# A change to a kernel

A Trainium2 kernel in raw Bass. Each change is traced through the code before it is run; then its result is given, and at the end why.

## The inputs

From the reference program:

~~~python
D_MODEL = 1024
BATCH = 1
SEQ = 256
DEPTH = 2
CHUNK = 64
EPS = 1e-6
LRU_WIDTH = D_MODEL
LRU_BLOCKS = 16
LRU_BLOCK_DIM = LRU_WIDTH // LRU_BLOCKS
LRU_CONV = 4
LRU_C = 8.0
RET_QK_DIM = 256
RET_V_DIM = 512
RET_HEADS = D_MODEL // RET_QK_DIM
RET_QK = RET_HEADS * RET_QK_DIM
RET_V = RET_HEADS * RET_V_DIM
ROPE_BASE = 10000.0
SC_WIDTH = D_MODEL
SC_CONV = 3
D_FF = 2816
SPLIT_SIZES = (LRU_WIDTH, LRU_WIDTH, RET_QK, RET_QK, RET_V, RET_V,
               SC_WIDTH, SC_WIDTH, SC_WIDTH, 3 * D_MODEL)
MIX_IN = sum(SPLIT_SIZES)
DEPTH_2 = 1
HEAD_DIM = 64
N_HEADS_A = 8
N_KV_A = 2
GROUP_A = N_HEADS_A // N_KV_A
WINDOW_A = 128
N_HEADS_B = 8
DILATED_PATTERNS = ((128, 1), (512, 4), (2048, 16))
WIDTH_A = N_HEADS_A * HEAD_DIM
WIDTH_B = N_HEADS_B * HEAD_DIM
D_MIX = WIDTH_A + WIDTH_B
KV_WIDTH_A = N_KV_A * HEAD_DIM
D_IN_PROJ = WIDTH_A + 2 * KV_WIDTH_A + 3 * WIDTH_B
N_BIAS_HEADS = N_HEADS_A + N_HEADS_B
NUM_BUCKETS = 32
MAX_DISTANCE = 1024
D_FF_2 = 4 * D_MODEL
def setup_inputs(seed=0):
    out = dict(first_inputs(seed))
    for name, value in second_inputs(seed + 1).items():
        if name != "x":
            out[name + "_2"] = value
    return out
def setup_inputs(seed=0):
    import zlib
    import numpy as np
    out = dict(_drawn_inputs(seed))
    spreads = {}
    factors = {'lru_b_a': 8.0,
     'lru_b_x': 8.0,
     'ffn2_pre_g': 3.499,
     'ffn2_post_g': 4.916,
     'g_pre_mix_2': 3.913,
     'sink_a_2': 8.0,
     'g_out_a_2': 33.301,
     'g_out_b_2': 34.359,
     'g_post_mix_2': 17.157,
     'g_pre_mlp_2': 20.73,
     'g_post_mlp_2': 26.655,
     'b_ple_gate_2': 38.738,
     'g_post_ple_2': 36.418}
    for name, (base, spread) in spreads.items():
        noise = np.random.default_rng([zlib.crc32(name.encode()), seed]).standard_normal(out[name].shape)
        drawn = base * np.exp(spread * noise) if base else spread * noise
        out[name] = __import__('jax').numpy.asarray(drawn.astype(out[name].dtype))
    for name, factor in factors.items():
        out[name] = (out[name] * factor).astype(out[name].dtype)
    return out
~~~

## The kernel

This version passes the check below. Parts that the changes do not touch are left out, as marked.

~~~python
from contextlib import ExitStack
import numpy as np
import concourse.bass as bass
from concourse import mybir
F32 = mybir.dt.float32
F32R = mybir.dt.float32r
I32 = mybir.dt.int32
ALU = mybir.AluOpType
ACT = mybir.ActivationFunctionType
AX_X = mybir.AxisListType.X
ds = bass.ds
P = 128
S = 256
D = 1024
DEPTH = 2
# ... lines 16 to 21 left out
KD = D // P
# ... lines 23 to 45 left out
V_CW, V_CB, V_BA, V_BX, V_LAM, V_SW, NV = 0, 4, 5, 6, 7, 8, 11
NVEC = DEPTH * NV
B0 = DEPTH * SLOTS
# ... lines 49 to 63 left out
for _l in range(DEPTH):
# ... lines 65 to 75 left out
for _l in range(DEPTH):
# ... lines 77 to 111 left out
    def __init__(self, sem, per, primed=0):
        self.sem, self.per, self.primed = sem, per, primed
    def at(self, l, k):
        return l * self.per + (self.primed + k)
class Chain:
    def __init__(self, eng, sem):
        self.eng, self.sem, self.n = eng, sem, 0
    def done(self, ins):
        ins.then_inc(self.sem, 1)
        self.n += 1
        self.eng.wait_ge(self.sem, self.n)
# ... lines 123 to 146 left out
def build(nc, t, out, scratch):
    ctx = ExitStack()
    with ctx:
# ... lines 150 to 153 left out
        def signal(name, per, primed=0):
# ... lines 155 to 159 left out
        u = sb("u", [P, 2, KD, S], F32R)
# ... lines 161 to 163 left out
        with ExitStack() as shared:
            a0 = shared.enter_context(nc.sbuf_tensor("a0", [P, 8 * (S + 3)], F32))
# ... lines 166 to 168 left out
        a1, a2, a4, a5 = (sb(f"a{i}", [P, 2048]) for i in (1, 2, 4, 5))
        act2 = sb("act2", [P, 2, 512])
# ... lines 171 to 178 left out
        vec = sb("vec", [P, KD, NVEC])
        small = sb("small", [P, 64])
        inv_freq = sb("inv_freq", [P, 1])
        minus_half = sb("minus_half", [P, KD])
        sink = sb("sink", [P, 8])
        soft = sb("soft", [P, 5, KD])
        rates = sb("rates", [P, 2, KD])
        ps = ctx.enter_context(nc.psum_tensor("ps", [P, 8, 512], F32))
        def tiles(a):
            return a[:, 0:2048].rearrange("p (k n) -> p k n", n=S)
        def by_token(a):
            return a[:, 0:2048].rearrange("p (t n) -> p t n", t=TT)
        rows, bias_rows = a1[0:32, D:2 * D], a0[0:32, 0:D]
        angle = probs[:, :, :].rearrange("p a n -> p (a n)")[:, 0:2 * S].rearrange("p (r n) -> p r n", r=2)
        xa_pad = a0[:, :].rearrange("p (k n) -> p k n", n=S + 3)
        prod_pad = a0[:, 0:8 * (S + 2)].rearrange("p (k n) -> p k n", n=S + 2)
        ple = a0[:, 0:TT * D].rearrange("p (t n) -> p t n", t=TT)
        attn_rows, v_attn = by_token(a5), a0[:, 0:1280].rearrange("p (t n) -> p t n", t=TT)
# ... lines 197 to 203 stand in the diff
        onehot, allowed = bias_rows[0:32, 0:REL], bias_rows[0:NHEAD, 512:512 + REL]
        rel = bias_rows[0:NHEAD, 0:REL]
        table = small[0:32, 32:32 + NHEAD]
        attn_ss, attn_ms, attn_rs = small[:, 32:40], small[:, 40:44], small[:, 52:56]
        post_ss, post_ms, post_rs = small[:, 48:52], small[:, 12:14], small[:, 14:16]
        ret_ss, ret_ms, ret_rs = small[:, 16:18], small[:, 18:20], small[:, 20:22]
        def flat(a):
            return a.rearrange("p k n -> p (k n)")
        h_parts = [(flat(h_hi[:, 8 * i:8 * i + 8, :]), flat(h_lo[:, 8 * i:8 * i + 8, :])) for i in range(2)]
        def parts(n):
            if n in ASIDE:
                return h_parts[0 if ASIDE[n] == G_GATE else 1]
            if n in LENT:
# ... lines 217 to 226 left out
        def col_sum(j):
            return act2[:, j % 2, :].rearrange("p (a n) -> p a n", a=2)
# ... lines 229 to 267 left out
        lru_w_loaded = signal("lru_w_loaded", 4 * 16)
        xa_ready = signal("xa_ready", 4)
        xc_ready = signal("xc_ready", KD)
        lru_gates = signal("lru_gates", KD)
        lru_acts = signal("lru_acts", KD)
        gated_x = signal("gated_x", KD, 2)
# ... lines 274 to 304 left out
        vec_loaded = [sem(f"vec_loaded{i}") for i in range(2)]
# ... lines 306 to 329 left out
        for l in range(DEPTH):
            for which, base in ((0, l * SLOTS), (1, l * SLOTS + FFN2)):
                w_in, w_o = w_ffn_in[which], w_ffn_out[which]
                for p in range(FFN_PAIRS):
                    n = base + (2 * p if p < FIRST_PAIRS else FFN_IN2 + 2 * (p - FIRST_PAIRS))
                    for part in range(2):
                        c = p * SLOTC + part * D_FF
                        SOURCE[n + part] = w_in[:, l * KD:l * KD + KD, c:c + SLOTC]
# ... lines 338 to 342 left out
            for name, count in STAGES:
                for j in range(count):
                    n = l * SLOTS + AT[name] + j
                    if name in V_HALF:
                        c = MC["v"] + D * V_HALF[name]
                        src = w_mix_in[:, l * KD + 2 * j:l * KD + 2 * j + 2, c:c + D]
                    elif name in ROW_FORM:
                        per, ks = ROW_FORM[name], 4 * ROW_FORM[name]
                        w, c0, k0 = (w_mix_in, MC[name], KD * l) if name in MC else (w_out[name], 0, ks * l)
                        k, c = k0 + 4 * (j % per), c0 + 512 * (j // per)
                        src = w[:, k:k + 4, c:c + 512]
                    elif name in MC:
                        src = w_mix_in[:, l * KD:l * KD + KD, MC[name] + SLOTC * j:MC[name] + SLOTC * (j + 1)]
                    else:
                        src = w_out[name][:, l * KD + 2 * j:l * KD + 2 * j + 2, :]
# ... lines 358 to 363 left out
        for part in range(2):
# ... lines 365 to 372 left out
        def row_bank(g, q):
            return ps[:, q if g == G_UP else 4 + q, :]
        def turned(g, tt, half):
            return ps[:, 4 + 2 * tt + half, :]
        def third_rows(g, tt):
            return act2[:, 0 if g % 3 == 2 else 1, S * tt:S * tt + S]
        def plain_gate(l, which, p):
            return p == 0 or p == 1 and 3 * l + 2 * which in THREE_HEADS
        def band(h):
            return (a1 if h % BANDS < 5 else a2)[:, (h % 5) * BIASW:(h % 5 + 1) * BIASW]
        def attended(h, tt):
            return ps[:, 6 + h // 4 % 2, S * tt + 64 * (h % 4):S * tt + 64 * (h % 4) + 64]
        def wide_halves(bank):
            return [ps[:, bank:bank + 2, S * i:S * i + S] for i in range(2)]
# ... lines 387 to 399 stand in the diff
            return slice(512 * (q % 2), 512 * (q % 2) + 512)
        block = ctx.enter_context(nc.Block())
        @block.sync
        def _(sp):
            for tt in range(TT):
                sp.dma_start(x[:, tt, :], t["x"].rearrange("b (t p) d -> p (b t) d", p=P)[:, tt, :]).then_inc(x_loaded[tt], 16)
            for i, n in enumerate(ORDER):
                src = SOURCE[n]
                if i == 0:
                    for part, loaded in ((0, first_half_loaded), (1, raw_loaded[0])):
                        sp.dma_start(raw[0][:, 1024 * part:1024 * part + 1024].rearrange("p (k n) -> p k n", n=SLOTC),
                                     src[:, 4 * part:4 * part + 4, :]).then_inc(loaded, 16)
                    continue
                if i >= RAW:
# ... lines 414 to 422 left out
        def _(pool):
            own = Chain(pool, pool_own)
            def until(sig, count):
                pool.wait_ge(sig, count)
# ... lines 427 to 444 left out
                    until(x_ready.sem, x_ready.at(g, 4))
                pool.dma_start(gain_row[:, :], after).then_inc(gain_loaded.sem, 16)
                if before is not None:
                    until(pre_scaled.sem, pre_scaled.at(g, 4))
                    pool.dma_start(pre_gain[:, :], before).then_inc(pre_gain_loaded.sem, 16)
            def gain_of(name, l):
                return bcast(t[name][ds(l, 1), :], D)
            def band_source(h):
                return bass.AP(tensor=scratch.tensor, offset=scratch.offset + h * 512, ap=[[1, P], [1, BIASW]])
            nc.gpsimd.memset(minus_half[:, :], -0.5).then_inc(halves_ready, 1)
            pool.wait_ge(halves_ready, 1)
            own.done(nc.gpsimd.memset(ident[:, :], 0.0))
            nc.gpsimd.affine_select(out=ident[:, :], in_=ident[:, :], compare_op=ALU.not_equal, fill=1.0,
# ... lines 458 to 464 stand in the diff
            for l in range(DEPTH):
                gains(3 * l, gain_of("ffn1_post_g", l), gain_of("mix_pre_g", l))
                G = nc.gpsimd
                lam = of_layer(l)[:, :, V_LAM]
                lam3, z, w, w2, s = (soft[:, i, :] for i in range(5))
                until(vec_ready, 1)
                own.done(G.tensor_scalar(lam3, lam, -1.0, 0.0, ALU.mult, ALU.max))
                own.done(G.tensor_scalar(w, lam3, 2.0, None, ALU.mult))
                own.done(G.tensor_tensor(z, w, lam, ALU.add))
                pool.sem_inc(lam_ready.sem, 1)
                until(lam_exp.sem, lam_exp.at(l, 1))
                own.done(G.tensor_scalar(w, z, 2.0, None, ALU.add))
                own.done(G.tensor_tensor(w, w, w, ALU.mult))
                own.done(G.tensor_tensor(w, w, minus_half[:, :], ALU.pow))
                own.done(G.tensor_tensor(w, w, z, ALU.mult))
                own.done(G.tensor_tensor(w2, w, w, ALU.mult))
                own.done(G.tensor_scalar(s, w2, 1.0 / 17, None, ALU.mult))
                for odd in (15, 13, 11, 9, 7, 5, 3):
                    own.done(G.tensor_scalar(s, s, 1.0 / odd, None, ALU.add))
                    own.done(G.tensor_tensor(s, s, w2, ALU.mult))
                own.done(G.tensor_scalar(s, s, 1.0, 8.0, ALU.add, ALU.mult))
                own.done(G.tensor_tensor(s, s, w, ALU.mult))
                own.done(G.tensor_scalar(lam3, lam3, 4.0, None, ALU.mult))
                own.done(G.tensor_tensor(rates[:, 0, :], s, lam3, ALU.add))
# ... lines 489 to 499 stand in the diff
                for h in range(HEADS):
                    until(ret_sum.sem, ret_sum.at(l, h + 1))
                    own.done(nc.gpsimd.tensor_scalar(ret_ms, ret_ss, 1.0 / HV, EPS, ALU.mult, ALU.add))
                    nc.gpsimd.tensor_tensor(ret_rs, ret_ms, minus_half[:, 0:2], ALU.pow).then_inc(ret_scale.sem, 1)
                boundary(3 * l + 2, 1.0)
                gains(3 * l + 2, gain_of("ffn2_post_g", l),
                      gain_of("ffn1_pre_g", l + 1) if l + 1 < DEPTH else gain_of("g_pre_mix_2", 0))
                if l == DEPTH - 1:
                    until(slot_used, ENTRY[3 * l + 2] + 3)
                    pool.dma_start(table, t["rel_bias_table_2"]).then_inc(consts_loaded, 16)
                    pool.dma_start(onehot, t["onehot"]).then_inc(consts_loaded, 16)
                    pool.dma_start(allowed, t["allowed"]).then_inc(consts_loaded, 16)
                    pool.wait_ge(rel_stored, 16)
# ... lines 513 to 517 left out
            for h in range(BANDS, NHEAD):
                pool.wait_ge(b["logits"], h - 9)
                loaded = b["bias_loaded0" if h % 2 == 0 else "bias_loaded1"]
                pool.dma_start(band(h), band_source(h)).then_inc(loaded, 16)
                pool.wait_ge(loaded, 16 * ((h - BANDS) // 2 + 1))
# ... lines 523 to 525 left out
            for kind in range(2):
# ... lines 527 to 533 left out
                if kind == 0:
                    pool.wait_ge(b["logits"], NHEAD)
                    pool.dma_start(a1[:, 0:2 * S].rearrange("p (t n) -> p t n", t=TT),
# ... lines 537 to 541 left out
            pool.dma_start(a2[:, 0:D], gain_of("b_ple_gate_2", 0)).then_inc(b["brow_loaded"], 16)
# ... lines 543 to 549 left out
        def _(act):
            A = nc.scalar.activation
            own = Chain(act, act_own)
            def head(n, only=None):
# ... lines 554 to 558 left out
                for c in range(2):
                    if only is None or only == c:
                        part = slice(c * size(n) // 2, (c + 1) * size(n) // 2)
# ... lines 562 to 568 left out
            def post_square(g, q, by):
# ... lines 570 to 573 left out
                A(a5[:, 512 * q:512 * q + 512], row_bank(g, q), ACT.Square, scale=D ** -0.5 / by,
                  accum_out=post_ss[:, q:q + 1]).then_inc(post_sum.sem, 1)
            def pre_squares(g, tt):
                for q in (2 * tt, 2 * tt + 1):
# ... lines 578 to 581 left out
                    A(a5[:, 512 * q:512 * q + 512], x[:, tt, halves(q)], ACT.Square, scale=D ** -0.5,
# ... lines 583 to 640 left out
            def silu(l, which, base, p):
# ... lines 642 to 645 left out
                if plain_gate(l, which, p):
                    A(act2[:, pair % 2, :], ps[:, 4 + 2 * p, :], ACT.Silu).then_inc(act_ready.sem, 1)
                else:
                    A(act2[:, pair % 2, :].rearrange("p (a n) -> p a n", a=2), wide_halves(0)[1], ACT.Copy)\
                     .then_inc(gate_low.sem, 1)
            def silu_of_sum(l, which, p):
                pair = FFN_PAIRS * which + p
                act.wait_ge(gate_summed.sem, gate_summed.at(l, pair + 1))
                A(act2[:, pair % 2, :], act2[:, pair % 2, :], ACT.Silu).then_inc(act_ready.sem, 1)
# ... lines 655 to 660 left out
            def feed_forward(l, which, base):
                for p in range(FFN_PAIRS):
# ... lines 663 to 675 left out
                    if which == 1 and l == DEPTH - 1 and p == 5:
# ... lines 677 to 696 left out
            def gelu(l, j):
                pair = slice(2 * j, 2 * j + 2)
                act.wait_ge(col_summed.sem, col_summed.at(l, col_index("ya", j) + 1))
                A(tiles(a2)[:, pair, :], tiles(a2)[:, pair, :], ACT.Gelu_apprx_tanh).then_inc(gelu_ready.sem, 1)
            def mixer(l):
                lv = of_layer(l)
                for name, count in STAGES:
                    for j in range(count):
                        n = l * SLOTS + AT[name] + j
                        m = AT[name] + j - MIX0
                        bank = (2 + j) % 4
                        pair = slice(2 * j, 2 * j + 2)
                        pv = ps[:, bank, :].rearrange("p (a n) -> p a n", a=2)
                        c = m - GATE0
                        if 0 <= c < KD:
                            act.wait_ge(lru_gates.sem, lru_gates.at(l, c + 1))
                            act.wait_ge(gated_x.sem, gated_x.at(l, c - 1))
# ... lines 714 to 723 stand in the diff
                            h = (m - 35) // 2
                            act.wait_ge(ret_turned.sem, ret_turned.at(l, h + 1))
                            for i in range(2):
                                A(h_hi[:, 4 * h + 2 * i:4 * h + 2 * i + 2, :], ret_bank(i).rearrange("p (k n) -> p k n", n=S),
                                  ACT.Copy).then_inc(ret_head.sem, 1)
                        if (name, j) in (("sc_out", 3), ("mix_out", 1)):
                            mix_heads(l, 0 if name == "sc_out" else 1)
                        if name == "g" and j % 2 == 1:
                            h = j // 2
                            act.wait_ge(ret_out.sem, ret_out.at(l, h + 1))
                            if h >= 1:
                                act.wait_ge(ret_scale.sem, ret_scale.at(l, h))
                            for tt in range(TT):
                                own.done(A(act2[:, 1, :], ps[:, 5 + tt, :], ACT.Square, accum_out=ret_ss[:, tt:tt + 1]))
# ... lines 738 to 751 left out
                        elif name == "ya":
                            A(tiles(a2)[:, pair, :], col_halves(j)[1], ACT.Copy).then_inc(col_low.sem, 1)
# ... lines 754 to 757 left out
                        elif name == "ga" and j % 2 == 1:
                            act.wait_ge(oa_ready.sem, oa_ready.at(l, 4))
                            for tt in range(TT):
                                A(columns_of(a5, j // 2, tt), half_bank(j // 2, tt), ACT.Sigmoid).then_inc(ga_ready.sem, 1)
                        elif name == "g" and j % 2 == 1:
# ... lines 763 to 765 left out
                            for tt in range(TT):
                                A(columns_of(a2, h % 2, tt), half_bank(h % 2, tt), ACT.Silu).then_inc(g_ready.sem, 1)
                        elif name == "sc":
                            A(tiles(a1)[:, pair, :], col_halves(j)[1], ACT.Copy).then_inc(col_low.sem, 1)
# ... lines 770 to 774 left out
                        elif name == "gb" and j % 2 == 1:
                            for tt in range(TT):
                                A(columns_of(a4, j // 2, tt), half_bank(j // 2, tt), ACT.Sigmoid).then_inc(gb_ready.sem, 1)
                        elif name == "gc" and j % 2 == 1:
                            for tt in range(TT):
                                act.wait_ge(ret_added.sem, ret_added.at(l, j + tt))
                                A(columns_of(a4, j // 2, tt), half_bank(j // 2, tt), ACT.Sigmoid).then_inc(gc_ready.sem, 1)
                        early(n)
                        if m == GATE0 + KD - 1:
                            act.wait_ge(lru_acts.sem, lru_acts.at(l, KD))
                            for k in range(KD):
                                ins = A(tiles(a5)[:, k, :], tiles(a5)[:, k, :], ACT.Exp, scale=rates[:, 1, k:k + 1])
                            ins.then_inc(decays_ready.sem, 1)
                        if m == GATE0 + KD + 1:
# ... lines 789 to 795 stand in the diff
               .then_inc(pos_loaded, 16)
            act.wait_ge(first_half_loaded, 16)
            head(0, 0)
            u_heads(0, 0)
            act.wait_ge(raw_loaded[0], 16)
            head(0, 1)
            u_heads(0, 1)
            head(1)
            head(2)
            head_copy(0, 0)
            head(3)
            head_copy(0, 1)
            head(4)
            for l in range(DEPTH):
# ... lines 810 to 852 left out
            for s in range(NHEAD):
# ... lines 854 to 861 left out
                for tt in range(TT):
                    c = 4 * (s % 2) + tt
                    A(act2[:, s % 2, S * tt:S * tt + S], act2[:, s % 2, S * tt:S * tt + S], ACT.Exp,
                      bias=small[:, 24 + c:25 + c], accum_out=probs[:, 0, 2 * s + tt:2 * s + tt + 1])\
                      .then_inc(b["exps"], 1)
                if s < 8:
                    for tt in range(TT):
                        c = 4 * (s % 2) + tt
                        A(probs[:, 1, 2 * s + tt:2 * s + tt + 1], sink[:, s:s + 1], ACT.Exp,
                          bias=small[:, 24 + c:25 + c]).then_inc(b["exps"], 1)
# ... lines 872 to 888 left out
            for part in range(2):
                for j in range(16 + part):
# ... lines 891 to 900 left out
                    if j < 8:
# ... lines 902 to 905 left out
                        if p < 2:
                            A(act2[:, p % 2, :], ps[:, 4 + p, :], ACT.Copy).then_inc(b["relu_low"], 1)
                        else:
                            A(act2[:, p % 2, :].rearrange("p (a n) -> p a n", a=2), wide_halves(2 * (p % 2))[1], ACT.Copy)\
# ... lines 910 to 918 left out
            for tt in range(TT):
                for q in (2 * tt, 2 * tt + 1):
                    act.wait_ge(b["gate_in"], q + 1)
                    A(a3[:, 512 * q:512 * q + 512], a3[:, 512 * q:512 * q + 512], ACT.Sigmoid).then_inc(b["gate_ready"], 1)
                for q in (2 * tt, 2 * tt + 1):
                    act.wait_ge(b["gated"], q + 1)
                    A(a5[:, 512 * q:512 * q + 512], a3[:, 512 * q:512 * q + 512], ACT.Square, scale=D ** -0.5,
                      accum_out=post_ss[:, q:q + 1]).then_inc(b["ple_sum"], 1)
        @block.vector
        def _(dve):
            V = nc.vector
            own = Chain(dve, dve_own)
            def rest(n, only=None):
                i = POS[n]
                for c in range(2):
                    if only is None or only == c:
                        part = slice(c * size(n) // 2, (c + 1) * size(n) // 2)
# ... lines 936 to 978 left out
            def u_rest(g, tt, half):
                dve.wait_ge(u_head.sem, u_head.at(g, 2 * tt + half + 1))
                ks, tok = slice(4 * half, 4 * half + 4), slice(P * tt, P * tt + P)
# ... lines 982 to 1038 left out
            def hidden(l, which, base, p):
# ... lines 1040 to 1044 left out
                if p == 0:
                    V.tensor_tensor(up, ps[:, 5, :], act2[:, pair % 2, :], ALU.mult).then_inc(mul_ready.sem, 1)
                else:
# ... lines 1048 to 1050 left out
                    V.tensor_tensor(up, up, act2[:, pair % 2, :], ALU.mult).then_inc(mul_ready.sem, 1)
                dve.wait_ge(mul_ready.sem, mul_ready.at(l, pair + 1))
                k = slice(2 * p, 2 * p + 2) if p < FIRST_PAIRS else slice(2 * (p - FIRST_PAIRS), 2 * (p - FIRST_PAIRS) + 2)
                split(mul2[:, pair % 2, :].rearrange("p (a n) -> p a n", a=2), h_hi[:, k, :], h_lo[:, k, :], h_ready.sem)
            def gate_sum(l, which, p):
                pair = FFN_PAIRS * which + p
                if not plain_gate(l, which, p):
                    dve.wait_ge(gate_low.sem, gate_low.at(l, pair + 1))
                    gate = act2[:, pair % 2, :].rearrange("p (a n) -> p a n", a=2)
# ... lines 1060 to 1068 left out
            ang, spins = a1[:, 0:S], a1[:, S:2 * S]
# ... lines 1070 to 1091 left out
            def feed_forward(l, which, base):
                own.restart()
                for p in range(FFN_PAIRS):
# ... lines 1095 to 1102 left out
                    if which == 1 and l == DEPTH - 1 and p == 4:
                        dve.wait_ge(rel_done, 1)
                        V.tensor_tensor(rel, ps[0:NHEAD, 4, 0:REL], allowed, ALU.add).then_inc(rel_ready, 1)
                    if p == FIRST_PAIRS - 1:
                        for r in range(FIRST_PAIRS):
                            ahead(base + 2 * FIRST_PAIRS + r)
                            if which == 1 and l == DEPTH - 1 and r == 4:
                                dve.wait_ge(rel_stored, 16)
                            early(base + 2 * FIRST_PAIRS + r)
                            if which == 0 and l == 0 and r == FIRST_PAIRS - 2:
                                dve.wait_ge(vec_turned, 1)
                                V.tensor_copy(vec[:, :, :], ps[:, 0, 0:KD * NVEC].rearrange("p (k v) -> p k v", v=NVEC))\
# ... lines 1115 to 1126 left out
            def recurrence(l, j):
                f = slice(512 * j, 512 * j + 512)
                own.done(V.scalar_tensor_tensor(a0[:, f], a5[:, f], 1.0, a0[:, f], ALU.add, ALU.mult))
                own.done(V.tensor_tensor(a1[:, f], a0[:, f], a1[:, f], ALU.mult))
                for c in (2 * j, 2 * j + 1):
                    g = slice(S * c, S * c + S)
                    own.done(V.tensor_tensor_scan(a0[:, g], a5[:, g], a1[:, g], 0.0, ALU.mult, ALU.add))
                dve.wait_ge(gelu_ready.sem, gelu_ready.at(l, j + 1))
                own.done(V.tensor_tensor(a0[:, f], a0[:, f], a2[:, f], ALU.mult))
                split(tiles(a0)[:, 2 * j:2 * j + 2, :], h_hi[:, 2 * j:2 * j + 2, :], h_lo[:, 2 * j:2 * j + 2, :], oa_ready.sem)
            def mix_rests(l, e):
                for tt in range(TT):
                    dve.wait_ge(mix_head.sem, mix_head.at(l, 2 * e + tt + 1))
                    ks, tok = slice(4 * e, 4 * e + 4), slice(P * tt, P * tt + P)
                    V.tensor_tensor(u_lo[:, ks, tok], half_bank(e, tt).rearrange("p (k n) -> p k n", n=P),
                                    u_hi[:, ks, tok], ALU.subtract).then_inc(mix_ready.sem, 1)
            def mixer(l):
                lv = of_layer(l)
                for name, count in STAGES:
                    for j in range(count):
# ... lines 1147 to 1149 left out
                        pair = slice(2 * j, 2 * j + 2)
                        pv = ps[:, bank, :].rearrange("p (a n) -> p a n", a=2)
                        c = m - GATE0
                        if 0 <= c < KD:
                            dve.wait_ge(lru_acts.sem, lru_acts.at(l, c + 1))
                            V.tensor_tensor(tiles(a1)[:, c, :], tiles(a1)[:, c, :], act2[:, 0, S * (c % 2):S * (c % 2) + S],
# ... lines 1156 to 1166 left out
                        if name in ("g", "sc") and (m - 34) % 2 == 0 and 0 <= (m - 34) // 2 < HEADS:
# ... lines 1168 to 1172 left out
                            for tt in range(TT):
                                ins = V.scalar_tensor_tensor(mul2[:, tt, :], ps[:, 5 + tt, :], ret_rs[:, tt:tt + 1],
                                                             columns_of(a2, h % 2, tt), ALU.mult, ALU.mult)
                            ins.then_inc(ret_scaled.sem, 1)
                        if name in ("g", "sc") and (m - 35) % 2 == 0 and 0 <= (m - 35) // 2 < HEADS:
                            h = (m - 35) // 2
                            for i in range(2):
                                dve.wait_ge(ret_head.sem, ret_head.at(l, 2 * h + i + 1))
                                ks = slice(4 * h + 2 * i, 4 * h + 2 * i + 2)
# ... lines 1182 to 1190 left out
                        for i in {("xa", 2): (0, 1), ("xa", 3): (2,), ("q", 0): (3,)}.get((name, j), ()):
                            dve.wait_ge(xa_ready.sem, xa_ready.at(l, i + 1))
                            for c in (2 * i, 2 * i + 1):
                                own.done(V.tensor_scalar(tiles(a1)[:, c, :], xa_pad[:, c, 3:3 + S],
                                                         lv[:, c, V_CW + 3:V_CW + 4], lv[:, c, V_CB:V_CB + 1],
                                                         ALU.mult, ALU.add))
                                for tap in (2, 1, 0):
                                    ins = V.scalar_tensor_tensor(tiles(a1)[:, c, :], xa_pad[:, c, tap:tap + S],
                                                                 lv[:, c, V_CW + tap:V_CW + tap + 1], tiles(a1)[:, c, :],
# ... lines 1200 to 1211 left out
                        if name in WIDE:
                            i = col_index(name, j)
                            part = tiles({"ya": a2, "sc": a1}[name])[:, pair, :] if name in ("ya", "sc") else col_sum(j)
# ... lines 1215 to 1221 left out
                        if name == "lru_out" and j % 2 == 1:
                            dve.wait_ge(slot_used, n + 1)
                            dve.wait_ge(ga_ready.sem, ga_ready.at(l, j + 1))
                            for tt in range(TT):
                                acc = columns_of(a5, j // 2, tt)
# ... lines 1227 to 1232 left out
                        elif name == "sh":
# ... lines 1234 to 1236 left out
                            V.tensor_tensor(prod_pad[:, pair, 2:2 + S], col_sum(j), tiles(a1)[:, pair, :], ALU.mult)\
                             .then_inc(sh_ready.sem, 1)
                            dve.wait_ge(sh_ready.sem, sh_ready.at(l, j + 1))
                            for c in (2 * j, 2 * j + 1):
                                own.done(V.tensor_scalar(tiles(a1)[:, c, :], prod_pad[:, c, 2:2 + S],
                                                         lv[:, c, V_SW + 2:V_SW + 3], None, ALU.mult))
                                for tap in (1, 0):
                                    own.done(V.scalar_tensor_tensor(
                                        tiles(a1)[:, c, :], prod_pad[:, c, tap:tap + S],
                                        lv[:, c, V_SW + tap:V_SW + tap + 1], tiles(a1)[:, c, :], ALU.mult, ALU.add))
                        elif name == "ret_out" and j % 4 == 3:
# ... lines 1248 to 1250 left out
                            for tt in range(TT):
                                acc = columns_of(a5, e, tt)
                                own.done(V.tensor_tensor(mul2[:, tt, :], half_bank(e, tt), columns_of(a4, e, tt), ALU.mult))
                                V.tensor_tensor(acc, acc, mul2[:, tt, :], ALU.add).then_inc(ret_added.sem, 1)
                        elif name == "sb":
                            dve.wait_ge(col_summed.sem, col_summed.at(l, i + 1))
                            own.done(V.tensor_tensor(tiles(a1)[:, pair, :], col_sum(j), tiles(a1)[:, pair, :], ALU.mult))
                            split(tiles(a1)[:, pair, :], h_hi[:, pair, :], h_lo[:, pair, :], oc_ready.sem)
                        elif name == "sc_out" and j % 2 == 1:
# ... lines 1260 to 1262 left out
                            for tt in range(TT):
                                acc = columns_of(a5, e, tt)
# ... lines 1265 to 1285 left out
            for l in range(DEPTH):
# ... lines 1287 to 1296 left out
            def weighed(g):
                d = slice(8 * g, 8 * g + 8)
# ... lines 1299 to 1308 left out
            def out_scaled(kind, tt):
                i, f = 2 * kind + tt, slice(512 * kind, 512 * kind + 512)
# ... lines 1311 to 1313 left out
            def out_rest(kind, tt, bank):
                dve.wait_ge(b["o_head"], 2 * kind + tt + 1)
                ks, tok = slice(4 * kind, 4 * kind + 4), slice(P * tt, P * tt + P)
# ... lines 1317 to 1325 left out
            for s in range(NHEAD):
# ... lines 1327 to 1331 left out
                for tt in range(TT):
                    o = P * tt + S - 1
                    bias = band(s)[:, o:o - S if o >= S else None:-1]
                    ins = V.scalar_tensor_tensor(act2[:, s % 2, S * tt:S * tt + S], ps[:, 2 + s % 2, S * tt:S * tt + S], 0.125,
                                                 bias, ALU.mult, ALU.add)
# ... lines 1337 to 1339 left out
                own.done(V.tensor_reduce(small[:, 24 + c:26 + c], act2[:, s % 2, :].rearrange("p (t n) -> p t n", t=2),
# ... lines 1341 to 1371 left out
            for part in range(2):
                for j in range(16 + part):
# ... lines 1374 to 1379 left out
                    if j < 8:
# ... lines 1381 to 1384 left out
                        else:
                            low = act2[:, p % 2, :].rearrange("p (a n) -> p a n", a=2)
                            V.tensor_tensor(low, wide_halves(2 * (p % 2))[0], low, ALU.add).then_inc(b["relu_summed"], 1)
                            dve.wait_ge(b["relu_summed"], p + 1)
                        V.scalar_tensor_tensor(mul2[:, p % 2, :], act2[:, p % 2, :], 0.0, act2[:, p % 2, :], ALU.max,
# ... lines 1390 to 1415 left out
            def gate_sum(q):
# ... lines 1417 to 1420 left out
                V.tensor_tensor(columns(a3, q), ps[:, q, :], columns(a2, q % 2), ALU.add).then_inc(b["gate_in"], 1)
# ... lines 1422 to 1450 left out
        def _(pe):
            M = nc.tensor.matmul
            def split_part(n, i):
                pe.wait_ge(split_done, 2 * POS[n] + i + 1)
            def column_slot(n, dst, act_hi, act_lo, k0=0, first=True, last=True):
                hi, lo = col_view(n)
                for a, k in [(a, k) for a in range(2) for k in range(KD)]:
                    if a == 0 and k % 4 == 0:
                        split_part(n, k // 4)
                    c = slice(P * a, P * a + P)
                    M(dst[a], hi[:, k, c], act_hi[:, k0 + k, :], start=first and k == 0, stop=False)
                    M(dst[a], hi[:, k, c], act_lo[:, k0 + k, :], start=False, stop=False)
                    ins = M(dst[a], lo[:, k, c], act_hi[:, k0 + k, :], start=False, stop=last and k == KD - 1)
                ins.then_inc(slot_used, 1)
            def wide_slot(n, bank0):
                hi, lo = col_view(n)
                for a, k in [(a, k) for a in range(2) for k in range(KD)]:
                    if a == 0 and k % 4 == 0:
                        split_part(n, k // 4)
                    c = slice(P * a, P * a + P)
                    M(ps[:, bank0 + a, :], hi[:, k, c], u[:, :, k, :], start=k == 0, stop=False)
                    ins = M(ps[:, bank0 + a, 0:S], lo[:, k, c], u_hi[:, k, :], start=False, stop=k == KD - 1)
                ins.then_inc(slot_used, 1)
            def row_part(n, ks, act_hi, act_lo, tts, first, last, bank0, turn_first=None):
                hi, lo = row_view(n)
                for i, k in enumerate(ks):
# ... lines 1477 to 1482 left out
                    for tt in tts:
                        tok = slice(P * tt, P * tt + P)
                        f, e = first and i == 0, last and i == len(ks) - 1
                        for a, (stat, mov) in enumerate(((act_hi, hi), (act_hi, lo), (act_lo, hi))):
                            for half in range(2):
                                ins = M(ps[:, bank0 + 2 * tt + half, :], stat[:, k, tok],
# ... lines 1489 to 1492 left out
            def last_rows(n, k0, act_hi, act_lo, done, bank0=4, ready=None, late=None, turn_first=None):
                for tt in range(TT):
# ... lines 1495 to 1501 left out
                    tok = slice(P * tt, P * tt + P)
                    hi, lo = row_view(n + 1)
                    for half in range(2):
                        for k in range(2):
                            if tt == 0 and half == 0:
                                split_part(n + 1, k)
                            for a, (stat, mov) in enumerate(((act_hi, hi), (act_hi, lo), (act_lo, hi))):
                                ins = M(ps[:, bank0 + 2 * tt + half, :], stat[:, k0 + 2 + k, tok],
# ... lines 1510 to 1513 left out
            def long_rows(g, n, k0, act_hi, act_lo, waits):
                for tt in range(TT):
# ... lines 1516 to 1523 left out
                    tok = slice(P * tt, P * tt + P)
                    hi, lo = row_view(n + 2)
                    for half in range(2):
                        for k in range(2):
                            if tt == 0 and half == 0:
                                split_part(n + 2, k)
                            for a, (stat, mov) in enumerate(((act_hi, hi), (act_hi, lo), (act_lo, hi))):
                                ins = M(ps[:, 4 + 2 * tt + half, :], stat[:, k0 + 4 + k, tok],
# ... lines 1532 to 1537 left out
            def keep_warm(n, bank=3):
                for _ in range(n):
                    M(ps[:, bank, 0:P], ident[:, :], ident[:, :], start=True, stop=True)
            def turn(g, tt):
                src, ready = (x, x_ready) if g == G_GATE else (rescaled, pre_scaled)
                for k in range(KD):
# ... lines 1544 to 1549 left out
            def head_slot(g, i, tt, turn_at=None):
                n = ENTRY[g] + i
                hi, lo = col_view(n)
                tok = slice(P * tt, P * tt + P)
                dst = ps[:, 4 + 2 * tt, S * i:S * i + S] if i < 2 else ps[:, 5 + 2 * tt, 0:S]
                for k in range(KD):
# ... lines 1556 to 1560 left out
                    for a, (stat, mov) in enumerate(((u_hi, hi), (u_hi, lo), (u_lo, hi))):
                        ins = M(dst, stat[:, k, tok], mov[:, k, :], start=k == 0 and a == 0, stop=k == KD - 1 and a == 2)
# ... lines 1563 to 1582 left out
            def turn_back(g, banks, first=0):
                pe.wait_ge(head_rows.sem, head_rows.at(g, 3 if g in THREE_HEADS and first == 0 else 4))
                for i, bk in enumerate(banks, first):
                    for tt in range(TT):
                        rows = mul2[:, tt, S * i:S * i + S] if i < 2 else third_rows(g, tt)
                        for a in range(2):
                            o = S * a + P * tt
                            ins = nc.tensor.transpose(ps[:, bk, o:o + P], rows[:, P * a:P * a + P], ident[:, :])
# ... lines 1591 to 1603 left out
                    turn_back(3 * l + 2 * which, (6,), 2)
                else:
                    wide_slot(n, 0)
                    turn_back(3 * l + 2 * which, (4, 5))
                    wide_slot(n + 1, 2)
            def feed_forward(l, which, base):
                for p in range(1, FIRST_PAIRS):
                    pair_slots(l, which, base, p)
                    if which == 1 and l == DEPTH - 1 and p == 4:
                        pe.wait_ge(consts_loaded, 48)
                        M(ps[0:NHEAD, 4, 0:REL], table, onehot, start=True, stop=True).then_inc(rel_done, 1)
                if which == 1 and l == DEPTH - 1:
                    pe.wait_ge(rel_ready, 1)
                for p in range(FIRST_PAIRS):
# ... lines 1618 to 1624 stand in the diff
                                                      ident[0:NVEC, 0:NVEC])
                        ins.then_inc(vec_turned, 1)
                if which == 0 and l == 0:
                    pe.wait_ge(vec_ready, 1)
                for p in range(FIRST_PAIRS, FFN_PAIRS):
                    pair_slots(l, which, base, p)
                first = FFN_PAIRS * which + FIRST_PAIRS
                long_rows(3 * l + 1 + 2 * which, base + FFN_OUT2, 0, h_hi, h_lo,
                          [[(h_ready.sem, h_ready.at(l, first + i + 1))] * TT for i in range(3)])
            def lru_gate(l, c):
                if c == 0:
# ... lines 1636 to 1645 stand in the diff
                    pe.wait_ge(v_ready0.sem, v_ready0.at(l, 2))
                    pe.wait_ge(v_ready1.sem, v_ready1.at(l, 2))
                    pe.wait_ge(q_ready.sem, q_ready.at(l, 4))
                    pe.wait_ge(k_ready.sem, k_ready.at(l, 4))
                else:
                    pe.wait_ge(ret_probs.sem, ret_probs.at(l, h))
                if h >= 2:
                    pe.wait_ge(ret_ready.sem, ret_ready.at(l, h - 1))
                for c in range(2):
                    M(ps[:, 4, 0:S], k_t[:, 2 * h + c, 0:P], q_t[:, 2 * h + c, :], start=c == 0, stop=c == 1)
                for c in range(2):
                    ins = M(ps[:, 4, S:S + P], k_t[:, 2 * h + c, P:S], q_t[:, 2 * h + c, P:S], start=c == 0, stop=c == 1)
                ins.then_inc(ret_scores.sem, 1)
            def attend(l, h):
# ... lines 1660 to 1662 left out
                pr, vs = probs[:, h % 2, :], slice(HV * h, HV * h + HV)
                M(ps[:, 5, :], pr[:, 0:P], v_rows[0][:, vs], start=True, stop=True)
                M(ps[:, 6, :], pr[:, P:S], v_rows[0][:, vs], start=True, stop=False)
                M(ps[:, 6, :], pr[:, S:S + P], v_rows[1][:, vs], start=False, stop=True).then_inc(ret_out.sem, 1)
# ... lines 1667 to 1681 left out
            def half_slot(n, k0, act_hi, act_lo, e, first, last):
                hi, lo = half_view(n)
                for i in range(4):
                    if i % 2 == 0:
                        split_part(n, i // 2)
                    for tt in range(TT):
                        tok = slice(P * tt, P * tt + P)
                        for a, (stat, mov) in enumerate(((act_hi, hi), (act_hi, lo), (act_lo, hi))):
                            ins = M(half_bank(e, tt), stat[:, k0 + i, tok], mov[:, i, :], start=first and i == 0 and a == 0,
                                    stop=last and i == 3 and a == 2)
                ins.then_inc(slot_used, 1)
            def turn_mixed(l, e):
                for tt in range(TT):
                    pe.wait_ge(mixed.sem, mixed.at(l, 2 * e + tt + 1))
                    for i in range(4):
                        ins = nc.tensor.transpose(half_bank(e, tt)[:, P * i:P * i + P],
                                                  columns_of(a5, e, tt)[:, P * i:P * i + P], ident[:, :])
# ... lines 1699 to 1720 left out
            def mixer(l):
                for name, count in STAGES:
                    for j in range(count):
# ... lines 1724 to 1727 left out
                        if 0 <= m - GATE0 < KD:
# ... lines 1729 to 1731 left out
                        if name in V_HALF:
                            if name == "v0" and j == 0:
                                pe.wait_ge(lru_acts.sem, lru_acts.at(l, KD))
# ... lines 1735 to 1778 left out
            for half in range(2):
                ins = M(ps[:, 4 + half, :], ones, first_row[:, 512 * half:512 * half + 512], start=True, stop=True)
# ... lines 1781 to 1783 left out
            for l in range(DEPTH):
# ... lines 1785 to 1791 left out
            def projection(first, last):
                for tile in range(first, last):
# ... lines 1794 to 1801 left out
                    part = slice(P * a, P * a + P)
                    if v:
                        M(dst, u_hi[:, k, part], hi[:, k, :], start=k == 0, stop=False)
                        M(dst, u_hi[:, k, part], lo[:, k, :], start=False, stop=False)
                        ins = M(dst, u_lo[:, k, part], hi[:, k, :], start=False, stop=k == KD - 1)
                    else:
                        M(dst, hi[:, k, part], u_hi[:, k, :], start=k == 0, stop=False)
                        M(dst, hi[:, k, part], u_lo[:, k, :], start=False, stop=False)
                        ins = M(dst, lo[:, k, part], u_hi[:, k, :], start=False, stop=k == KD - 1)
                    if tile % 16 == 15:
                        ins.then_inc(slot_used, 1)
            def logits(first):
                if first >= 2:
                    pe.wait_ge(b["logits"], first)
                for tt in range(TT):
                    for h in (first, first + 1):
                        part = slice(64 * (h % 2), 64 * (h % 2) + 64)
# ... lines 1819 to 1824 left out
                        ins = M(ps[:, 2 + h % 2, S * tt:S * tt + S], a3[part, q_off + P * tt:q_off + P * tt + P],
# ... lines 1826 to 1828 left out
            def turn_exps(h):
# ... lines 1830 to 1832 left out
                for kt in range(2):
                    for tt in range(TT):
                        ins = nc.tensor.transpose(ps[:, 4 + h % 2, S * kt + P * tt:S * kt + P * tt + P],
                                                  act2[:, h % 2, S * tt + P * kt:S * tt + P * kt + P], ident[:, :])
                ins.then_inc(b["turned"], 1)
            def weigh(h):
# ... lines 1839 to 1842 left out
                for tt in range(TT):
                    for kt in range(2):
                        ins = M(attended(h, tt), mul2[:, h % 2, S * kt + P * tt:S * kt + P * tt + P],
# ... lines 1846 to 1853 left out
            def out_rows(k, tt):
# ... lines 1855 to 1864 left out
                tok = slice(P * tt, P * tt + P)
                for c, (stat, mov) in enumerate(((h_hi, hi), (h_hi, lo), (h_lo, hi))):
                    for half in range(2):
                        ins = M(ps[:, 2 * tt + half, :], stat[:, k, tok], mov[:, i, 512 * half:512 * half + 512],
# ... lines 1869 to 1925 left out
            for part in range(2):
# ... lines 1927 to 1935 left out
                for j in range(8):
                    n = (B_DN if part == 0 else B_DN2) + j
                    if n == B_DN2 + 4:
                        pe.wait_ge(b["relu_summed"], 16)
                        pe.wait_ge(b["p_loaded"], 16)
                        for c in range(2):
                            for tt in range(TT):
                                ins = nc.tensor.transpose(ps[:, 0, S * c + P * tt:S * c + P * tt + P],
                                                          a1[:, S * tt + P * c:S * tt + P * c + P], ident[:, :])
# ... lines 1945 to 1962 left out
_INS = ["x", "positions", "ffn1_pre_g", "ffn1_w_in", "ffn1_w_out", "ffn1_post_g", "mix_pre_g", "w_mix_in",
        "lru_conv_w", "lru_conv_b", "lru_w_a", "lru_b_a", "lru_w_x", "lru_b_x", "lru_lambda", "w_lru_out",
# ... lines 1965 to 1985 left out
~~~

## The check

Each version is built for the chip and then run in the instruction-level simulator with its race detector on. The run must end, and the outputs must be finite and agree with the reference within bounds. A version can fail by a data race, a semaphore race, a deadlock, NaN or inf, wrong values, a read of memory that it has not written, or a refusal by the build. The simulator fills memory that was never written with NaN and refuses most reads of bytes that still belong to an earlier tile.

## Change 1, to the kernel above

~~~diff
--- before.py
+++ after.py
@@ -197,7 +197,7 @@
         out_gain, attn_junk = a2[:, BIASW:BIASW + D], a0[:, 1280:1280 + S]
         rescaled = by_token(a4)
         first_row, ones = a4[0:1, 0:D], a4[0:1, D:D + P]
-        lru_w = a2[:, :].rearrange("p (m c n) -> p m c n", m=2, c=KD)
+        lru_w = a2[:, 1024:2048].rearrange("p (c n) -> p c n", c=KD)
         q_t, k_t = tiles(a3), tiles(a4)
         v_rows = [a0, a1]
         pre_ss, pre_ms, pre_rs = small[:, 0:4], small[:, 4:8], small[:, 8:12]
@@ -387,13 +387,17 @@
         def bcast(row, n):
             return row.broadcast_to([P, n])
         VECTORS = [(slice(v, v + NV * (DEPTH - 1) + 1, NV), slice(0, D), t[name]) for v, name in (
-            (V_CB, "lru_conv_b"), (V_BA, "lru_b_a"), (V_BX, "lru_b_x"), (V_LAM, "lru_lambda"))]
+            (V_CB, "lru_conv_b"), (V_BA, "lru_b_a"), (V_LAM, "lru_lambda"))]
         for l in range(DEPTH):
             VECTORS += [(slice(l * NV + V_CW, l * NV + V_CW + 4), slice(0, D), t["lru_conv_w"][l]),
                         (slice(l * NV + V_SW, l * NV + V_SW + 3), slice(0, D), t["sc_conv_w"][l])]
         def load_vectors(queue, vectors, loaded):
             for part, cols, src in vectors:
                 queue.dma_start(rows[part, cols], src).then_inc(loaded, 16)
+        def load_swapped(queue, loaded):
+            for e in range(2):
+                queue.dma_start(rows[V_BX:V_BX + NV * (DEPTH - 1) + 1:NV, :].rearrange("l (c e i) -> l c e i", e=2, i=64)[:, :, 1 - e, :],
+                                t["lru_b_x"].rearrange("l (c e i) -> l c e i", e=2, i=64)[:, :, e, :]).then_inc(loaded, 16)
         def of_layer(l):
             return vec[:, :, l * NV:l * NV + NV]
         def halves(q):
@@ -458,7 +462,7 @@
                                     base=0, pattern=[[-1, P]], channel_multiplier=1).then_inc(ident_ready, 1)
             pre(0, 0)
             pre(0, 1)
-            load_vectors(pool, VECTORS[3:], vec_loaded[1])
+            load_vectors(pool, VECTORS[2:], vec_loaded[1])
             pool.dma_start(sink[:, :], bcast(t["sink_a_2"], 8)).then_inc(b["sink_loaded"], 16)
             pool.dma_start(decay[:, :, :].rearrange("p h n -> p (h n)"), t["decay"]).then_inc(decay_loaded, 16)
             own.restart()
@@ -489,11 +493,10 @@
                 own.done(G.tensor_scalar(rates[:, 1, :], rates[:, 0, :], -2.0, None, ALU.mult))
                 pool.sem_inc(rates_ready.sem, 1)
                 until(ret_ready.sem, ret_ready.at(l, 0))
-                own.done(nc.gpsimd.memset(a2[:, :], 0.0))
                 for m, name in enumerate(("lru_w_a", "lru_w_x")):
                     w = t[name].rearrange("l (c e) i j -> e i (l c) j", e=2)
                     for e in range(2):
-                        pool.dma_start(lru_w[64 * e:64 * e + 64, m, :, 64 * e:64 * e + 64],
+                        pool.dma_start(lru_w[64 * e:64 * e + 64, :, 64 * (m ^ e):64 * (m ^ e) + 64],
                                        w[e, :, ds(l * KD, KD), :]).then_inc(lru_w_loaded.sem, 16)
                 boundary(3 * l + 1, 0.5)
                 gains(3 * l + 1, gain_of("mix_post_g", l), gain_of("ffn2_pre_g", l))
@@ -714,10 +717,12 @@
                             if c == 0:
                                 act.wait_ge(rates_ready.sem, rates_ready.at(l, 1))
                                 act.wait_ge(xc_ready.sem, xc_ready.at(l, KD))
-                            own.done(A(tiles(a5)[:, c, :], ps[:, 4 + c % 4, 0:S], ACT.Sigmoid,
-                                       bias=lv[:, c, V_BA:V_BA + 1]))
-                            A(act2[:, 0, S * (c % 2):S * (c % 2) + S], ps[:, 4 + c % 4, S:2 * S], ACT.Sigmoid,
-                              bias=lv[:, c, V_BX:V_BX + 1])
+                            for e in range(2):
+                                here, there = slice(64 * e, 64 * e + 64), slice(64 - 64 * e, 128 - 64 * e)
+                                gates = ps[:, 4 + 2 * (c % 2) + e, 0:S]
+                                own.done(A(tiles(a5)[here, c, :], gates[here, :], ACT.Sigmoid, bias=lv[here, c, V_BA:V_BA + 1]))
+                                A(act2[here, 0, S * (c % 2):S * (c % 2) + S], gates[there, :], ACT.Sigmoid,
+                                  bias=lv[there, c, V_BX:V_BX + 1])
                             A(tiles(a0)[:, c, :], tiles(a5)[:, c, :], ACT.Tanh, scale=rates[:, 0, c:c + 1])\
                               .then_inc(lru_acts.sem, 1)
                         if name in ("g", "sc") and (m - 35) % 2 == 0 and 0 <= (m - 35) // 2 < HEADS:
@@ -789,7 +794,8 @@
                             A(a0[:, 0:2048], a0[:, 0:2048], ACT.Sqrt).then_inc(roots_ready.sem, 1)
             act.dma_start(first_row, t["ffn1_pre_g"][0:1, :]).then_inc(first_row_loaded, 16)
             act.dma_start(inv_freq[:, :], t["inv_freq"]).then_inc(pos_loaded, 16)
-            load_vectors(act, VECTORS[0:3], vec_loaded[0])
+            load_vectors(act, VECTORS[0:2], vec_loaded[0])
+            load_swapped(act, vec_loaded[0])
             pre_squares(0, 0)
             pre_squares(0, 1)
             act.dma_start(a0[:, 0:S].bitcast(I32), bcast(t["positions"].rearrange("(a n) -> a n", a=1), S))\
@@ -1618,7 +1624,7 @@
                     pe.wait_ge(h_ready.sem, h_ready.at(l, FFN_PAIRS * which + (FIRST_PAIRS if p == FIRST_PAIRS - 2 else p + 1)))
                     row_slot(base + 2 * FIRST_PAIRS + p, (2 * p, 2 * p + 1), h_hi, h_lo, p == 0, False)
                     if which == 0 and l == 0 and p == FIRST_PAIRS - 2:
-                        for loaded, count in zip(vec_loaded, (3, len(VECTORS) - 3)):
+                        for loaded, count in zip(vec_loaded, (4, len(VECTORS) - 2)):
                             pe.wait_ge(loaded, 16 * count)
                         for k in range(KD):
                             ins = nc.tensor.transpose(ps[:, 0, NVEC * k:NVEC * k + NVEC], rows[0:NVEC, P * k:P * k + P],
@@ -1636,10 +1642,11 @@
                     pe.wait_ge(xa_ready.sem, xa_ready.at(l, 3))
                 pe.wait_ge(xc_ready.sem, xc_ready.at(l, c + 1))
                 pe.wait_ge(lru_w_loaded.sem, lru_w_loaded.at(l, 64))
-                if c >= 4:
-                    pe.wait_ge(lru_acts.sem, lru_acts.at(l, c - 3))
-                for m in range(2):
-                    ins = M(ps[:, 4 + c % 4, S * m:S * m + S], lru_w[:, m, c, :], tiles(a1)[:, c, :], start=True, stop=True)
+                if c >= 2:
+                    pe.wait_ge(lru_acts.sem, lru_acts.at(l, c - 1))
+                for e in range(2):
+                    part = slice(64 * e, 64 * e + 64)
+                    ins = M(ps[:, 4 + 2 * (c % 2) + e, 0:S], lru_w[part, c, :], tiles(a1)[part, c, :], start=True, stop=True)
                 ins.then_inc(lru_gates.sem, 1)
             def scores(l, h):
                 if h == 0:
~~~

### Trace

1. Hunks in the diff's order.
 - `lru_w`: from all of `a2` as `[P, 2, 8, 128]` to `a2[:, 1024:2048]` as `[P, 8, 128]`.
 - `VECTORS` loses `lru_b_x`. The new `load_swapped` writes rows of `V_BX` in `rows` (`a1[0:32, D:2D]`) with two DMAs.
 - Pool loads `VECTORS[2:]` on `vec_loaded[1]`.
 - Pool drops the memset of `a2` and changes the destination columns of four weight DMAs on `lru_w_loaded`.
 - ScalarE: four half-partition Sigmoids per chunk in place of two full ones, from banks `4 + 2 * (c % 2) + e`.
 - ScalarE queue: `VECTORS[0:2]`, then `load_swapped`, both on `vec_loaded[0]`.
 - TensorE: wait counts for the vector transposes become `(4, len(VECTORS) - 2)`.
 - `lru_gate`: two matmuls with K=64, banks 4/5 or 6/7, and a reuse wait from `c >= 2`.

2. Weight layout. Is any column of the stationary operand left unwritten now that the memset is gone? The destination is `lru_w[64 * e:64 * e + 64, :, 64 * (m ^ e):...]`.
 - (m=0,e=0): partitions 0-63, columns 0-63, weight a.
 - (m=1,e=0): partitions 0-63, columns 64-127, weight x.
 - (m=0,e=1): partitions 64-127, columns 64-127, weight a.
 - (m=1,e=1): partitions 64-127, columns 0-63, weight x.
 These four blocks cover `[128, 8, 128]` exactly. Each destination is `[64, 8, 64]`, and the source `w[e, :, ds(l*KD, KD), :]` is `[64, 8, 64]`. The four DMAs give 64, the `per` of `lru_w_loaded`, and PE waits `at(l, 64)`. No printed read takes `a2[:, 0:1024]` as weights any more.

3. Removed memset. Did it carry an ordering that the DMAs relied on? The order was `until(ret_ready...)`, memset, wait on `own`, then the DMAs. The `until` stays directly in front of the DMAs on the Pool queue, so they still issue only after the release that covered the memset. That release was good for the whole of `a2`, and the new area is a subset. `own` counts itself through `self.n`, so one fewer `done` shifts no printed constant. In layer 1 `ret_ready.at(1, 0)` covers layer 0's heads, the same release as before. No new hazard appears.

4. Later users of `a2`. "ya" writes `tiles(a2)[:, pair, :]` on ScalarE. Could that overwrite weights still being read? The weights stay inside `a2`, and ScalarE waits `lru_gates.at(l, c + 1)` for every c up to 7 in its own loop. "ya" was unsafe before those waits in the old layout too, and neither stage order nor waits move. The lower half no longer holds weights, so it only became freer.

5. Matmul result. For e=0, `lru_w[0:64, c, :]` (K=64, M=128) against `tiles(a1)[0:64, c, :]` gives bank 4 or 6: partitions 0-63 are gate a of block 0, partitions 64-127 are gate x of block 0. For e=1, the bank is 5 or 7: partitions 0-63 are gate x of block 1, partitions 64-127 are gate a of block 1. The old block diagonal added only zero products, so the sums agree.
 Is the form legal? Both operands start at partition 0 or both at 64, and the output starts at 0. The Trainium skill's page on TensorE gives row positions 0/32/64/96 taken from where the operands start. Output is 256 fp32 columns, inside one bank.
 Two different row tiles may run at once. PSUM forbids them the same bank, and here they use 4 against 5, or 6 against 7. Chunk c+2 returns to the bank with the same e, so with the same row tile.

6. One increment for two matmuls. `ins.then_inc(lru_gates.sem, 1)` sits on e=1 only. Can e=0 still be writing? The TensorE page states that matmuls start and end in program order, across row tiles too, and calls one increment on the last of them sound. It closes.

7. Bank reuse. c=0 uses 4,5; c=1 uses 6,7; c=2 uses 4,5 after `lru_acts.at(l, 1)`, one completed Tanh, which is chunk 0. At c=5, `at(l, 4)` means chunks 0-3 are done, and chunk 3 held 6,7. At c=7, `at(l, 6)` covers chunk 5. The Tanh follows all four Sigmoids on a strict FIFO engine. The one Sigmoid with no `own` wait after it in the chunk is the e=1 gate x; the old gate x stood in the same relation to the Tanh, and FIFO execution puts its PSUM read before the Tanh completes.

8. Entry and exit. Banks 5, 6 and 7 are taken one or two chunks sooner. Their earlier printed users include the feed-forward rows and the turned halves read by `u_rest`, which must end before `u` is complete. Chunk 0 waits `xa_ready.at(l, 3)`, produced from slots that consume `u`. The `q` and `k` columns are evacuated from `(2 + j) % 4`, banks 0-3. After the gates, "v0" waits `lru_acts.at(l, KD)`. Some stage lines between are left out; nothing printed puts another writer there.

9. Deadlock. PE now stops at c=2 for ScalarE's chunk 0. ScalarE chunk 0 needs `lru_gates` 1, `rates_ready`, and `xc_ready` for all 8. The last convolution is issued at `("q", 0)`. VectorE waits `lru_acts` 1 at `m == GATE0`, and that wait comes before the convolutions of the same trip; since `lru_acts` 1 needs all 8 `xc_ready`, `("q", 0)` must lie before GATE0. It therefore needs no PE trip at GATE0+2. In the middle, PE c=5 needs ScalarE c=3, which needs `gated_x.at(l, 2)`, i.e. VectorE chunk 1. All point backwards.

10. ScalarE halves. e=0: `here` 0-63, `there` 64-127. `a5[0:64]` gets gate a of block 0; `act2[0:64]` gets gate x from bank partitions 64-127. e=1: `a5[64:128]` takes partitions 64-127 of bank 5/7, and `act2[64:128]` takes 0-63. Both match step 5. Is an input at 64 with an output at 0 legal? The operand rule asks each operand's partitions to come from its own dim 0; the Trainium skill states no rule that ScalarE input and output start alike. The bias starts where the input does, and all starts are 0 or 64 with 64 partitions.
 The `act2` slot is guarded by `gated_x.at(l, c - 1)` with 2 primed: at c=2 that requires one real increment, chunk 0. Tanh reads all 128 partitions of `a5` after both `own.done` calls.

11. Bias. `load_swapped` writes row positions (c, 1-e, i) from source (c, e, i). After the transpose, `vec[64*(1-e)+i, c, V_BX]` holds b_x of block e. For e=0 that is partitions 64-127 = `there`; for e=1, 0-63 = `there`. Correct. The row slice 6:18:11 is rows 6 and 17, shape `[2, 8, 64]` on both sides; `t["lru_b_x"]` was already used as `[2, 1024]`. Both halves are written, so no NaN reaches the transpose. No other printed use of `V_BX` exists.

12. Counts. `VECTORS` has 3 + 4 = 7 entries. `vec_loaded[0]`: 2 + 2 = 4 DMAs, wait 64. `vec_loaded[1]`: entries 2..6, 5 DMAs, wait 16 * (7 - 2) = 80. `V_LAM` moved to index 2 and lands in the second group. All 22 rows are covered.

13. Weighing. Layout, bias swap, counts and bank reuse all agree. The riskiest new access is the shifted Sigmoid from partitions `there` into `here`; its values are closed by `64 * (m ^ e)` together with `[:, :, 1 - e, :]`, and its bank by `lru_acts.at(l, c - 1)`. What remains is a builder restriction on shifted partitions that nothing printed supports. The forecast is a pass.

Verdict before the run: it passes the check (chance of passing: 86 in 100).

### Result

The version passed the check. It also gave the right result on a Trainium2 chip.

## Why change 1 passed

A near version failed with a data race:

~~~text
PsumBankConflict: PSUM bank conflict (core 0): PE WRITE(ps) and the earlier PE WRITE(ps) both use PSUM bank 4, partitions 0-31, and nothing orders them: the earlier instruction is PE instruction #1318 and engine PE is only synchronized with PE instructions through #1269. PSUM collision: two Tensor Engine matmuls from different row tiles (stationary operands at SBUF partitions 0 and 64, tiling mode 64x128) write the same PSUM bank quadrant (partitions 0-127 and 0-127) without ordering. The PE array runs different row tiles of one tiling mode concurrently; on trn2 this is NRT error 1004 (PSUM_COLLISION) at 4 or more fp32 columns per matmul and silently wrong sums at 1-2 columns.
[cut]
~~~

From that version to this one:

~~~diff
--- before.py
+++ after.py
@@ -720,5 +720,5 @@
                             for e in range(2):
                                 here, there = slice(64 * e, 64 * e + 64), slice(64 - 64 * e, 128 - 64 * e)
-                                gates = ps[:, 4 + c % 4, S * e:S * e + S]
+                                gates = ps[:, 4 + 2 * (c % 2) + e, 0:S]
                                 own.done(A(tiles(a5)[here, c, :], gates[here, :], ACT.Sigmoid, bias=lv[here, c, V_BA:V_BA + 1]))
                                 A(act2[here, 0, S * (c % 2):S * (c % 2) + S], gates[there, :], ACT.Sigmoid,
@@ -1643,9 +1643,9 @@
                 pe.wait_ge(xc_ready.sem, xc_ready.at(l, c + 1))
                 pe.wait_ge(lru_w_loaded.sem, lru_w_loaded.at(l, 64))
-                if c >= 4:
-                    pe.wait_ge(lru_acts.sem, lru_acts.at(l, c - 3))
+                if c >= 2:
+                    pe.wait_ge(lru_acts.sem, lru_acts.at(l, c - 1))
                 for e in range(2):
                     part = slice(64 * e, 64 * e + 64)
-                    ins = M(ps[:, 4 + c % 4, S * e:S * e + S], lru_w[part, c, :], tiles(a1)[part, c, :], start=True, stop=True)
+                    ins = M(ps[:, 4 + 2 * (c % 2) + e, 0:S], lru_w[part, c, :], tiles(a1)[part, c, :], start=True, stop=True)
                 ins.then_inc(lru_gates.sem, 1)
             def scores(l, h):
~~~

The change was most easily broken in the output address of the two K=64 matmuls in `lru_gate`. Their stationary operands start at partitions 0 and 64, so they are different row tiles, which the PE array may run at the same time. The PSUM page of the Trainium skill forbids two row tiles in one bank at once, and queue order does not help.

`M(ps[:, 4 + 2 * (c % 2) + e, 0:S], ...)` keeps them apart: banks 4 and 5 for even chunks, 6 and 7 for odd ones. A bank comes back only with the same `e`, hence the same row tile, after `lru_acts.at(l, c - 1)`, which means chunk c-2 has been read.

The near version wrote `ps[:, 4 + c % 4, S * e:S * e + S]`: disjoint columns, one bank. Its message names bank 4 and operands at partitions 0 and 64. Those are likely the `e == 0` and `e == 1` matmuls of one chunk with `c % 4 == 0`; only #1318 is given an id, and it is not tied to a line. With two banks per chunk only two chunks fit in banks 4 to 7, so the reuse wait had to move from `c >= 4` to `c >= 2`. The old kernel's full 128-partition matmuls used a single row tile, so sharing a bank between `m` values was safe.

The trace in hindsight. Step 5 decided it: different row tiles, banks 4 against 5 or 6 against 7, same row tile on return. Step 7's counts recompute: c=5 waits for four Tanhs, c=7 for six. Step 12's do too: 64 and 80. 

Steps 4, 8 and 9 rested partly on left-out lines: stage order, other users of banks 4 to 7, and the producers behind `xa_ready`. The simulator pass supports them for this kernel. The step 10 doubt about a ScalarE input at partition 64 with an output at 0 is settled by the build and by the correct chip result. The near version was not run on a chip as far as the result says; its message and the PSUM page agree on error 1004.

To carry over. When a full-height matmul is split into matmuls whose operands start at partitions 0 and 64, check that unordered ones write different PSUM banks or quadrants, since disjoint columns of one bank quadrant still collide. Then recount the reuse wait for the smaller number of chunks that fit.
